# A change to a kernel

A Trainium2 kernel in Tile. Each change is traced through the code before it is run; then its result is given, and at the end why.

## The inputs

From the reference program:

~~~python
D_MODEL = 2048
BATCH = 1
SEQ = 256
DEPTH = 1
CTX_LEN = 256
GRID_W = 64
MIX_W = 2 * D_MODEL
SSD_W = MIX_W // 2
SSD_HEADS = 32
SSD_HEAD_DIM = SSD_W // SSD_HEADS
SSD_GROUPS = 8
SSD_STATE = 128
SSD_CHUNK = 128
CONV_W = 5
MLP_W = MIX_W - SSD_W
MLP_GROUPS = 16
MLP_GROUP_DIM = MLP_W // MLP_GROUPS
MLP_CHUNK = 128
GN = SSD_GROUPS * SSD_STATE
XBC_W = SSD_W + 2 * GN
DT_W = 2 * SSD_HEADS
IN_W = XBC_W + DT_W + SSD_W + 3 * MLP_W
EPS = 1e-6
kernel_name = "hybrid_ssd_chunkmlp_prefix_dit"
_drawn_inputs = setup_inputs
def setup_inputs(seed: int = 0) -> dict:
    key = jax.random.key(seed)
    ks = jax.random.split(key, 20)
    D = D_MODEL
    nrm = jax.random.normal
    x = nrm(ks[0], (BATCH, SEQ, D), jnp.float32)
    c = nrm(ks[1], (BATCH, D), jnp.float32)
    ctx = nrm(ks[2], (BATCH, CTX_LEN, D), jnp.float32)
    c_ctx = nrm(ks[3], (D,), jnp.float32)
    w_ada = nrm(ks[4], (DEPTH, D, 3 * D), jnp.float32) * (0.5 * D ** -0.5)
    b_ada = 0.01 * nrm(ks[5], (DEPTH, 3 * D), jnp.float32)
    g_pre = 1.0 + 0.05 * nrm(ks[6], (DEPTH, D), jnp.float32)
    g_post = 1.0 + 0.05 * nrm(ks[7], (DEPTH, D), jnp.float32)
    w_in = nrm(ks[8], (DEPTH, D, IN_W), jnp.float32) * D ** -0.5
    conv_w = nrm(ks[9], (DEPTH, CONV_W, XBC_W), jnp.float32) * CONV_W ** -0.5
    conv_b = 0.01 * nrm(ks[10], (DEPTH, XBC_W), jnp.float32)
    u_dt = jax.random.uniform(ks[11], (DEPTH, 2, SSD_HEADS), jnp.float32)
    dt0 = jnp.exp(u_dt * (np.log(0.1) - np.log(0.001)) + np.log(0.001))
    dt_bias = dt0 + jnp.log(-jnp.expm1(-dt0))
    a_log = jnp.log(jax.random.uniform(ks[12], (DEPTH, 2, SSD_HEADS), jnp.float32, 1.0, 16.0))
    d_skip = 1.0 + 0.1 * nrm(ks[13], (DEPTH, SSD_HEADS), jnp.float32)
    g_ssd = 1.0 + 0.05 * nrm(ks[14], (DEPTH, SSD_W), jnp.float32)
    g_v = 1.0 + 0.05 * nrm(ks[15], (DEPTH, MLP_W), jnp.float32)
    w_s = nrm(ks[16], (DEPTH, MLP_GROUPS, MLP_CHUNK, MLP_CHUNK), jnp.float32) * (0.5 * MLP_CHUNK ** -0.5)
    b_s = 1.0 + 0.05 * nrm(ks[17], (DEPTH, MLP_GROUPS, MLP_CHUNK), jnp.float32)
    g_mlp = 1.0 + 0.05 * nrm(ks[18], (DEPTH, MLP_W), jnp.float32)
    w_out = nrm(ks[19], (DEPTH, MIX_W, D), jnp.float32) * MIX_W ** -0.5
    return {"x": x, "c": c, "ctx": ctx, "c_ctx": c_ctx, "w_ada": w_ada, "b_ada": b_ada,
            "g_pre": g_pre, "g_post": g_post, "w_in": w_in, "conv_w": conv_w, "conv_b": conv_b,
            "dt_bias": dt_bias, "a_log": a_log, "d_skip": d_skip, "g_ssd": g_ssd, "g_v": g_v,
            "w_s": w_s, "b_s": b_s, "g_mlp": g_mlp, "w_out": w_out}
def setup_inputs(seed=0):
    import zlib
    import numpy as np
    out = dict(_drawn_inputs(seed))
    spreads = {}
    factors = {'ctx': 5.583,
     'c_ctx': 5.269,
     'b_ada': 4.933,
     'g_post': 3.74,
     'conv_b': 8.0,
     'd_skip': 5.914,
     'g_ssd': 5.385,
     'g_v': 8.0,
     'b_s': 6.198,
     'g_mlp': 5.461}
    for name, (base, spread) in spreads.items():
        noise = np.random.default_rng([zlib.crc32(name.encode()), seed]).standard_normal(out[name].shape)
        drawn = base * np.exp(spread * noise) if base else spread * noise
        out[name] = __import__('jax').numpy.asarray(drawn.astype(out[name].dtype))
    for name, factor in factors.items():
        out[name] = (out[name] * factor).astype(out[name].dtype)
    return out
~~~

## The kernel

This version passes the check below. Parts that the changes do not touch are left out, as marked.

~~~python
from contextlib import ExitStack
import concourse.bass as bass
import concourse.tile as tile
from concourse import mybir
from concourse.masks import make_identity
from concourse._compat import with_exitstack
F32 = mybir.dt.float32
F32R = mybir.dt.float32r
BF16 = mybir.dt.bfloat16
AF = mybir.ActivationFunctionType
ALU = mybir.AluOpType
PSUM = bass.MemoryType.PSUM
P = 128
D = 2048
KT = D // P
TOK = 512
EPS = 1e-6
NGRP = 8
FIRST = (0, 1, 2, 3, 12, 13, 15)
REST = tuple(i for i in range(32) if i not in FIRST)
NST = len(FIRST)
WST = 64 + NST * P
WH = 64 + 3 * P
NSING = 4
KD = 12
XROW = ((6, 7, 8, 9), (10, 11, 12, 13, 14), (), (), (), (), (), (15,))
LAST = (-1, 4, 5, 0, 1, 2, 3, 6)
WSSD = (0, 1, 2, 3, 4, 12, 5, 6, 13, 7, 8, 14, 9, 10, 15, 11)
C_BADA, C_GPRE, C_GSSD, C_GMLP, C_BS, C_CW, C_CB, C_GPOST, NPC = 0, 48, 64, 80, 96, 112, 272, 304, 320
def _tile_order():
    order = []
    for g in range(NGRP):
        order += [2 * g, 2 * g + 1, 16 + g, 24 + g]
    return order
@with_exitstack
def tile_hybrid_ssd_mlp(
    ctx: ExitStack,
    tc: tile.TileContext,
    xch: bass.AP,
    xtok: bass.AP,
    ccols: bass.AP,
    crow: bass.AP,
    wada: bass.AP,
    pcols: bass.AP,
    dtp: bass.AP,
    dskip: bass.AP,
    gv: bass.AP,
    wst: bass.AP,
    wxbc: bass.AP,
    wlat: bass.AP,
    wsp: bass.AP,
    wout: bass.AP,
    out: bass.AP,
):
    nc = tc.nc
    ORDER = _tile_order()
    def mkpool(**kw):
        return tc.tile_pool(reuse_waits="tile", **kw)
    cpool = ctx.enter_context(mkpool(name="cpool", bufs=1))
    hpool = ctx.enter_context(mkpool(name="hpool", bufs=1))
    wp = {}
    def load_raw(src, name):
        raw = wp["raw"].tile([P, 2048], F32, tag="raw", name=name)
        nc.sync.dma_start(raw, src)
        return raw
    def split(raw, n, name):
        hi = wp["spl"].tile([P, n], F32R, tag="hi", name=f"hi_{name}")
        lo = wp["spl"].tile([P, n], F32R, tag="lo", name=f"lo_{name}")
        nc.scalar.copy(hi, raw)
        nc.vector.tensor_tensor(lo, raw, hi.bitcast(F32), op=ALU.subtract)
        return hi, lo
    ypad = ctx.enter_context(mkpool(name="ypad", bufs=1, side="right"))
    ypad.tile([P, 120], F32, name="ypad")
    ypool = ctx.enter_context(mkpool(name="ypool", bufs=1, side="right"))
    y = ypool.tile([P, 4, 2, 512], F32, tag="big16", name="y")
    st = ExitStack()
    stx = st.enter_context(mkpool(name="stx", bufs=1, side="right"))
    wp["spl"] = st.enter_context(mkpool(name="spl0", bufs=3, side="right"))
    st2 = st.enter_context(mkpool(name="st2", bufs=2, side="right"))
    st3 = st.enter_context(mkpool(name="st3", bufs=3, side="right"))
    stp = st.enter_context(mkpool(name="stp", bufs=1, side="right"))
    wp["raw"] = st.enter_context(mkpool(name="raw0", bufs=6, side="right"))
    pc = cpool.tile([P, NPC], F32, name="pc")
    nc.scalar.dma_start(pc[:, 0:C_GSSD], pcols[:, 0:C_GSSD])
    ident = cpool.tile([P, P], F32, name="ident")
    make_identity(nc, ident)
    ones = cpool.tile([P, P], F32, name="ones")
    nc.vector.memset(ones, 1.0)
    def tri(pool, name, sgn, strict):
        t = pool.tile([P, P], F32, name=name)
        nc.gpsimd.memset(t, 1.0)
        nc.gpsimd.affine_select(
            out=t, in_=t, pattern=[[sgn, P]], compare_op=ALU.is_gt if strict else ALU.is_ge,
            fill=0.0, base=0, channel_multiplier=-sgn,
        )
        return t
    tri_le = tri(cpool, "tri_le", 1, False)
    tri_ge = tri(cpool, "tri_ge", -1, False)
    tri_lt = tri(cpool, "tri_lt", 1, True)
    tri_gt = tri(cpool, "tri_gt", -1, True)
    dsk = cpool.tile([P, 32], F32, name="dsk")
    hab = stp.tile([P, KT, 2, 2], F32, name="hab")
    bab = stp.tile([P, KT, 2], F32, name="bab")
    nc.vector.tensor_scalar(bab[:, :, 0], pc[:, C_BADA + 16 : C_BADA + 32], 1.0, None, op0=ALU.add)
    nc.vector.tensor_copy(bab[:, :, 1], pc[:, C_BADA : C_BADA + 16])
    gate = cpool.tile([P, 32], F32, name="gate")
    nc.gpsimd.memset(gate, 0.0)
    cpool.tile([P, 64], F32, name="cpad")
    hhi = [hpool.tile([P, TOK], F32R, name=f"hhi{k}") for k in range(KT)]
    hlo = [hpool.tile([P, TOK], F32R, name=f"hlo{k}") for k in range(KT)]
    def mm3(ps, whi, wlo, k, start, stop, lat_only=False):
        s = slice(256, 512) if lat_only else slice(0, 512)
        nc.tensor.matmul(ps, lhsT=whi, rhs=hhi[k][:, s], start=start, stop=False)
        nc.tensor.matmul(ps, lhsT=whi, rhs=hlo[k][:, s], start=False, stop=False)
        nc.tensor.matmul(ps, lhsT=wlo, rhs=hhi[k][:, s], start=False, stop=stop)
    def bc(ap, axis, n):
        u = ap.unsqueeze(axis)
        shp = list(u.shape)
        shp[axis] = n
        return u.to_broadcast(shp)
    def yseg(j):
        return y[:, j % 4, j // 4]
# ... lines 123 to 125 left out
    slot = (1, 2, 0, 3)
# ... lines 127 to 129 left out
    at = yseg(0)[:, 256:512].rearrange("p (t h) -> p t h", t=4)
    fold = yseg(7)[:, 256:320]
    nc.vector.tensor_reduce(fold, ident.rearrange("p (g m) -> p m g", g=2), axis=mybir.AxisListType.X, op=ALU.add)
    acp = ctx.enter_context(mkpool(name="acp", bufs=2, space=PSUM))
    sps = ctx.enter_context(mkpool(name="sps", bufs=6, space=PSUM))
    def spt(shape, name):
        return sps.tile(shape, F32, tag="s", name=name)
    xT = stx.tile([P, KT, TOK], F32, name="xT")
    epsc = stp.tile([P, 1], F32, name="epsc")
    nc.vector.memset(epsc, EPS)
    sc = stp.tile([P, KT, 32], F32, name="sc")
    nc.vector.memset(sc, 0.0)
    sc2 = stp.tile([P, KT, 2], F32, name="sc2")
    nc.sync.dma_start(sc2, ccols)
    sqr = st3.tile([P, WST], F32, tag="wst", name="sqr")[:, 0:512], stp.tile([P, 512], F32, name="sqf")
    cb, cbj = (yseg(2), yseg(3)), yseg(0)
    part = {}
    sel = stp.tile([P, 4, 32], F32, name="sel")
# ... lines 148 to 150 left out
    UNITS = [(kt,) for kt in range(NSING)] + [(m, m + 1) for m in range(NSING, KT, 2)]
    def ada_place(ci):
        if ci < 2 * NSING:
            return ci // 2, 64, 8 * (ci % 2), 8
        return (ci - 2 * NSING) // 4 + NSING, 128, 4 * (ci % 4 - 1), 4
    def ada_load(*cs):
        for ci in cs:
            if ci >= 2 * NSING and ci % 4 == 3:
                ada_load2(ci)
            else:
                ada_raw[ci] = load_raw(wada[ci], f"ada_{ci}")
    ada_ps = {}
    def ada_rows(c):
        u, k0 = c // 2, 8 * (c % 2)
        if k0 == 0:
            ada_ps[u] = spt([P, 512], f"psada{u}")
        ps = ada_ps[u]
        raw = ada_raw.pop(c)
        for kk in range(8):
            g = kk % 4
            nc.tensor.matmul(ps[32 * g : 32 * g + 32, 0:256], lhsT=sc[:, k0 + kk, :], rhs=raw[:, kk * 256 : (kk + 1) * 256],
                             start=k0 == 0 and kk < 4, stop=k0 > 0 and kk >= 4)
    def ada_keep(u):
        cp = st2.tile([P, 256], F32, tag="cp", name=f"adac{u}")
        nc.vector.tensor_copy(cp, ada_ps[u][:, 0:256])
        ada_ps[u] = cp, ada_ps[u][:, 256:260]
    def ada_sum(u):
        cp, pt = ada_ps[u]
        for q in range(2):
            nc.tensor.matmul(pt[:, 2 * q : 2 * q + 2], lhsT=cp[:, q * P : (q + 1) * P], rhs=sel[:, 0, 0:2],
                             start=True, stop=True)
    def ada_one(u):
        pt = ada_ps.pop(u)[1]
        for q in range(2):
            nc.scalar.activation(hab[:, u, q, :], pt[:, 2 * q : 2 * q + 2], AF.Identity, bias=bab[:, u, q : q + 1])
    def ada_mm(ci):
        u, n, k0, nk = ada_place(ci)
        if k0 == 0:
            ada_ps[u] = spt([P, 512], f"psada{u}")
        ps = ada_ps[u]
        raw = ada_raw.pop(ci)
        for kk in range(nk):
            k = k0 + kk
            for g in range(4):
                o = (kk * 4 + g) * n
                nc.tensor.matmul(ps[32 * g : 32 * g + 32, 0:n], lhsT=sc[:, k, :], rhs=raw[:, o : o + n],
                                 start=k == 0, stop=k == (KT if u < NSING else KD) - 1)
    def ada_part(u, i):
        q, v = divmod(i, 2)
        if i == 0:
            part[u] = ada_raw.pop(4 * u - 2 * NSING), st2.tile([P, 4, 2], F32, tag="part", name=f"part{u}")
        raw, acc = part[u]
        nc.vector.scalar_tensor_tensor(cbj, raw[:, q * 512 : (q + 1) * 512], 1.0, cb[v], op0=ALU.mult, op1=ALU.mult,
                                       accum_out=acc[:, q, v : v + 1])
    def ada_bias(u):
        acc = part[u][1]
        m = UNITS[u][0]
        if u == len(UNITS) - 1:
            nc.vector.memset(pc[:, C_GSSD : C_GSSD + 1], 0.0)
            nc.vector.memset(dsk[:, 0:1], 0.0)
        nc.vector.tensor_tensor(acc, acc, bc(bab[:, m : m + 2].rearrange("p k q -> p (k q)"), 2, 2), op=ALU.add)
    def ada_fin(u):
        ps = ada_ps.pop(u)
        n = 64 * len(UNITS[u])
        tr = st2.tile([P, 128], F32, tag="row", name=f"adat{u}")
        nc.vector.transpose(tr[:, 0:n], ps[:, 0:n])
        m = UNITS[u][0]
        b = part.pop(u)[1] if u in part else bc(bab[:, m], 2, 2)
        nc.vector.tensor_tensor(hab[:, m : m + n // 64].rearrange("p k q v -> p (k q) v"),
                                tr[:, 0:n].rearrange("p (q r) -> p q r", r=32)[:, :, 0:2], b, op=ALU.add)
    ET = mybir.EngineType
# ... lines 222 to 224 left out
    def wst_load(kt):
        w = st3.tile([P, WST], F32, tag="wst", name=f"wst{kt}")
        nc.sync.dma_start(w, wst[kt])
        wraw[kt] = w
# ... lines 229 to 231 left out
    def ada_load2(c):
        ada_raw[c] = raw = wp["raw"].tile([P, 2048], F32, tag="raw", name=f"ada_{c}")
        for hf in range(2):
            nc.sync.dma_start(raw[:, hf * 1024 : (hf + 1) * 1024], wada[c][:, hf * 1024 : (hf + 1) * 1024])
    ada_load2(1)
    wraw[0] = st3.tile([P, WST], F32, tag="wst", name="wst0")
# ... lines 238 to 246 left out
    def warm(*ns):
        for n in ns:
            nc.tensor.matmul(psw[:, 0:n], lhsT=ones, rhs=ones[:, 0:1].to_broadcast([P, n]), start=True, stop=True)
    warm(512, 512, 512)
    pcv = [acp.tile([P, 512], F32, tag="acc", name=f"pscb{v}") for v in range(2)]
# ... lines 252 to 276 left out
    rc = stp.tile([P, KT], F32, name="rc")
# ... lines 278 to 286 left out
    for i in range(6):
        psx.append(spt([P, 512], f"psx{i}") if i < 4 else acp.tile([P, 512], F32, tag="acc", name=f"psx{i}"))
# ... lines 289 to 291 left out
    def split_hi(kt, a=0, b=WST):
        if a == 0:
            sp0[kt] = (wp["spl"].tile([P, WST + 64], F32R, tag="hi", name=f"hi_st{kt}"),
                       wp["spl"].tile([P, WST - 64], F32R, tag="lo", name=f"lo_st{kt}"))
        nc.scalar.copy(sp0[kt][0][:, 64 + a : 64 + b], wraw[kt][:, a:b])
    def split_dt(kt):
        hi = sp0[kt][0]
        nc.vector.tensor_tensor(hi[:, 0:64], wraw[kt][:, 0:64], hi[:, 64:P].bitcast(F32), op=ALU.subtract)
    def split_lo(kt, a=64, b=WST):
        hi, lo = sp0[kt]
        nc.vector.tensor_tensor(lo[:, a - 64 : b - 64], wraw[kt][:, a:b], hi[:, 64 + a : 64 + b].bitcast(F32), op=ALU.subtract)
    def scale_x(kt):
        nc.vector.scalar_tensor_tensor(xT[:, kt, :], xT[:, kt, :], pc[:, C_GPRE + kt : C_GPRE + kt + 1], rb,
                                       op0=ALU.mult, op1=ALU.mult)
    def make_h(kt, i):
        t = (hhi[kt], xT[:, kt, :])[i]
        for v, s in enumerate((slice(256, 512), slice(0, 256))):
            nc.scalar.activation(t[:, s], xT[:, kt, s], AF.Identity, bias=hab[:, kt, 1, v : v + 1],
                                 scale=hab[:, kt, 0, v : v + 1])
    def make_hs(kt, i):
        a, b = hab[:, kt, 0], hab[:, kt, 1]
        t = (hhi[kt], xT[:, kt, :])[i]
        nc.scalar.activation(t[:, 256:512], xT[:, kt, 256:512], AF.Identity, bias=b[:, 0:1], scale=a[:, 0:1])
        nc.vector.tensor_scalar(t[:, 0:256], xT[:, kt, 0:256], a[:, 1:2], b[:, 1:2], op0=ALU.mult, op1=ALU.add)
    def make_hl(kt):
        nc.vector.tensor_tensor(hlo[kt], xT[:, kt, :], hhi[kt].bitcast(F32), op=ALU.subtract)
    def dt_tok():
        nc.scalar.copy(zdt, psdt)
        ps = spt([P, 4, 64], "pstok")
        for t in range(4):
            nc.tensor.matmul(ps[:, slot[t], :], lhsT=zdt[:, t * P : (t + 1) * P], rhs=fold, start=True, stop=True)
        nc.vector.tensor_tensor(zt.rearrange("p (t h) -> p t h", t=4), ps, bc(dtc, 1, 4), op=ALU.add)
    def row_steps(kt):
        m = [("m", i) for i in range(-1, NST)]
# ... lines 326 to 356 left out
    STEPS = {"a": ada_mm, "f": ada_fin, "v": lambda ui: ada_part(*ui), "b": ada_bias, "r": ada_rows, "x": scale_x, "e": make_hl, "s": lambda ni: make_hs(*ni), "k": ada_keep, "g": ada_sum, "o": ada_one,
             "h": lambda ni: make_h(*ni), "c": split_hi, "c1": lambda n: split_hi(n, 0, WH), "c2": lambda n: split_hi(n, WH), "d": split_dt, "l": split_lo,
             "l1": lambda n: split_lo(n, 64, WH), "l2": lambda n: split_lo(n, WH)}
    def dt_mm(kt, low):
        nc.tensor.matmul(psdt, lhsT=sp0[kt][0][:, 0:P], rhs=(hhi, hlo)[low][kt], start=kt == 0 and not low,
                         stop=kt == KT - 1 and bool(low))
    def step(kt, what, i):
        if what in STEPS:
            STEPS[what](i)
        elif what == "z":
            nc.vector.tensor_copy(zq[i], psx[4 + i])
        elif what == "t":
            dt_tok()
        elif i < 0:
            dt_mm(kt, 0)
            if kt == KT - 1:
                dt_mm(kt, 1)
        elif what == "w":
            dt_mm(kt, 1)
        elif what in "pq":
            whi, wlo = sp0[kt]
            wh = whi[:, (i + 1) * P : (i + 2) * P]
            if what == "p":
                nc.tensor.matmul(psx[i], lhsT=wh, rhs=hhi[kt], start=kt == 0, stop=False)
                nc.tensor.matmul(psx[i], lhsT=wlo[:, i * P : (i + 1) * P], rhs=hhi[kt], start=False, stop=False)
            else:
                nc.tensor.matmul(psx[i], lhsT=wh, rhs=hlo[kt], start=False, stop=False)
        else:
            whi, wlo = sp0[kt]
            mm3(psx[i], whi[:, (i + 1) * P : (i + 2) * P], wlo[:, i * P : (i + 1) * P], kt,
                kt == 0 and i < 6, kt == KT - 1 and i != 3, ORDER[FIRST[i]] >= 24)
    split_hi(0, 0, WH)
    scale_x(0)
# ... lines 390 to 399 left out
    for kt in range(KT):
        cs = (2 * kt + 6, 2 * kt + 7) if kt + 3 < KT else ()
        q = 0 if kt < NSING - 2 or kt % 2 else 2
        ada_load(*cs[:q])
        if kt < KT - 2:
            wst_load(kt + 2)
        ada_load(*cs[q:])
        for what, i in row_steps(kt):
            step(kt, what, i)
        if kt == KT - 3:
            nc.sync.dma_start(dtc, dtp[0:1].partition_broadcast(P))
# ... lines 411 to 419 left out
    cv1 = cvs.enter_context(mkpool(name="cv1", bufs=1))
    cv2 = cvs.enter_context(mkpool(name="cv2", bufs=2))
    cv3 = cvs.enter_context(mkpool(name="cv3", bufs=3))
    stream = [wxbc[i] for i in range(len(REST))] + [wlat[i] for i in range(64)]
    stream += [wout[16 + j] for j in range(16)] + [wout[j] for j in WSSD]
    hold = {2 * (len(stream) - 16 + n) + hf: 4 * (j - 12) + 2 * hf
# ... lines 426 to 428 left out
    def load_to(n):
        while pos[0] < min(n, len(stream)):
            raws[pos[0]] = load_raw(stream[pos[0]], f"w{pos[0]}")
            pos[0] += 1
    def raw_half(u):
        load_to(u // 2 + 3)
        return raws[u // 2][:, (u % 2) * 1024 : (u % 2 + 1) * 1024]
    def split_hi(u):
        raw = raw_half(u)
        hi = wp["spl"].tile([P, 1024], F32R, tag="hi", name=f"hi_w{u}")
        nc.scalar.copy(hi, raw)
        halves[u] = (hi, None)
    def split_lo(u):
        hi = halves[u][0]
        lo = wp["spl"].tile([P, 1024], F32R, tag="lo", name=f"lo_w{u}")
        nc.vector.tensor_tensor(lo, raw_half(u), hi.bitcast(F32), op=ALU.subtract)
        halves[u] = (hi, lo)
    def split_to(n):
        while pos[1] < min(n, 2 * len(stream)):
            u = pos[1]
            raw = raw_half(u)
            if u in hold:
                for q in range(2):
                    rq, t = raw[:, q * 512 : (q + 1) * 512], hold[u] + q
                    nc.scalar.copy(hhi[t], rq)
                    nc.vector.tensor_tensor(hlo[t], rq, hhi[t].bitcast(F32), op=ALU.subtract)
            else:
                halves[u] = split(raw, 1024, f"w{u}")
            pos[1] += 1
    def half(u):
        if pos[1]:
            split_to(u + 4)
        else:
            later(0.1, lambda: split_hi(u + 3))
            later(1.4, lambda: split_lo(u + 3))
        return halves.pop(u)
# ... lines 465 to 467 left out
    def later(dt, fn):
        queue.append((now[0] + dt, seq[0], fn))
        seq[0] += 1
    def pump(dt=0.0, flush=False):
        now[0] += dt
        while True:
            due = [q for q in queue if flush or q[0] <= now[0]]
            if not due:
                return
            q = min(due)
            queue.remove(q)
            q[2]()
    done = {}
    def conv_tile(i, src, d0, ds):
# ... lines 482 to 486 left out
        T = {}
        def tap0():
            if ch < 16:
                o = cv3.tile([P, n], F32, tag="xs", name=f"xbc{i}")
            else:
                o = cv2.tile([P, n], F32, tag="cs" if lat else "bs", name=f"xbc{i}")
            nc.scalar.activation(o, src, AF.Identity, bias=pc[:, C_CB + i : C_CB + i + 1], scale=cw[:, 2:3])
            T["o"] = o
        def taps():
# ... lines 496 to 498 left out
            for k in (0, 1, 3, 4):
                s = k - 2
                parts = [(o4, src4, 64)]
                if not lat:
                    parts.append((o[:, 0:256], src[:, 0:256], 256))
                for (a, z, w) in parts:
                    o0, o1 = max(0, -s), w - max(0, s)
                    ao = a[..., o0:o1]
                    zi = z[..., o0 + s : o1 + s]
                    nc.vector.scalar_tensor_tensor(ao, zi, cw[:, k : k + 1], ao, op0=ALU.mult, op1=ALU.add)
        def silu():
            nc.scalar.activation(T["o"], T["o"], AF.Silu)
            done[i] = T["o"]
        later(d0, tap0)
        later(d0 + 0.9, taps)
        later(d0 + ds, silu)
    dtt = cv1.tile([P, 4, 64], F32, name="dtt")
    ed = cv1.tile([P, 384], F32, name="ed")
    acol = yseg(7)[:, 384:512].rearrange("p (a h) -> p a h", a=4)
    arow = yseg(6)[0:32].rearrange("p (a q) -> p a q", a=4)
    acs = drp.tile([32, 4 * P], F32, name="acs")
    eu = ed.rearrange("p (u h) -> p u h", h=32)
    def wctx(t, d):
        return eu[:, 4 + t if d == 0 else t]
    def wlt(d):
        return eu[:, 3 - d]
    eac = ed[:, 192:320].rearrange("p (c d h) -> p c d h", c=2, d=2)
    eat = ed[:, 320:384].rearrange("p (d h) -> p d h", d=2)
    def dt_all():
        nc.scalar.activation(A, A, AF.Exp)
        nc.vector.scalar_tensor_tensor(e, zt, -1.0, zt, op0=ALU.mult, op1=ALU.min)
        split_hi(0)
        nc.scalar.activation(e, e, AF.Exp)
        split_lo(0)
        split_hi(1)
        nc.vector.tensor_scalar(s1, e, 2.0, None, op0=ALU.add)
        nc.vector.reciprocal(s1, s1)
        split_hi(2)
        nc.vector.tensor_tensor(s1, s1, e, op=ALU.mult)
        nc.vector.tensor_tensor(s2, s1, s1, op=ALU.mult)
        nc.vector.tensor_scalar(pl, s2, 2.0 / 15.0, None, op0=ALU.mult)
        split_lo(1)
        for m in (13, 11, 9, 7, 5, 3):
            nc.vector.scalar_tensor_tensor(pl, pl, 2.0 / m, s2, op0=ALU.add, op1=ALU.mult)
        nc.vector.scalar_tensor_tensor(pl, pl, 2.0, s1, op0=ALU.add, op1=ALU.mult)
        nc.vector.scalar_tensor_tensor(dtt.rearrange("p t h -> p (t h)"), zt, 0.0, pl, op0=ALU.max, op1=ALU.add)
        nc.vector.scalar_tensor_tensor(at, dtt, -1.0, bc(A, 1, 4), op0=ALU.mult, op1=ALU.mult)
        split_lo(2)
    def dt_decay():
        psd = spt([P, 384], "psd")
        pu = psd.rearrange("p (u h) -> p u h", h=32)
        a8 = at.rearrange("p t (d h) -> p (t d) h", d=2)
        terms = [
            (tri_lt, slice(0, 3), slice(3, 8, 2)),
            (tri_gt, slice(3, 6), slice(0, 5, 2)),
            (ones, slice(1, 5, 3), slice(3, 5)),
            (tri_le, slice(6, 9, 2), slice(0, 7, 6)),
            (tri_ge, slice(7, 10, 2), slice(1, 8, 6)),
            (ones, slice(10, 12), slice(0, 8, 7)),
        ]
        for n, (m, dst, src) in enumerate(terms):
            nc.tensor.matmul(pu[:, dst, :], lhsT=m, rhs=a8[:, src, :], start=n == 0, stop=n == len(terms) - 1)
        nc.scalar.activation(ed, psd, AF.Exp)
    def dt_weights():
        d8 = dtt.rearrange("p t (d h) -> p (t d) h", d=2)
        nc.vector.tensor_tensor(eu[:, 0:3], eu[:, 0:3], d8[:, 3:8:2], op=ALU.mult)
        nc.vector.tensor_tensor(eu[:, 3:6], eu[:, 3:6], d8[:, 0:5:2], op=ALU.mult)
    def dt_rows():
        psa = spt([32, 4, P], "psa")
        for d in range(2):
            for c in range(2):
                nc.tensor.matmul(psa[:, d * 2 + c, :], lhsT=at[:, 3 * c, d * 32 : (d + 1) * 32],
                                 rhs=tri_le if d == 0 else tri_ge, start=True, stop=True)
        nc.scalar.copy(arow, psa)
    def dt_out():
        nc.gpsimd.dma_start(acs, arow.rearrange("h a q -> h (a q)"))
        row_load(0)
    def dt_cols():
        pst = spt([P, 4, 32], "pst")
        for a in range(4):
            nc.tensor.transpose(pst[:, a, :], arow[:, a, :], ident[0:32, 0:32])
        nc.scalar.mul(acol, pst, -1.0)
    rows_ = {}
    def row_load(g):
        if g >= NGRP:
            return
        R = cv1.tile([P, 4, 2, 2, P], F32, tag="R", name=f"R{g}")
        nc.gpsimd.dma_start(R.rearrange("p h d c q -> p (h d c q)"),
                            acs[4 * g : 4 * g + 4, :].rearrange("h x -> (h x)").unsqueeze(0).partition_broadcast(P))
        rows_[g] = R
    gs_ = {}
    def hp(ap):
        return ap.rearrange("p (h q) -> p h q", h=4)
    def by_pe(g, what):
        return g == 0 or g == NGRP - 1 and what != "x0"
    def turn(T, src, nm):
        nc.vector.transpose(T.rearrange("p (b g c) -> p g b c", b=4, g=4), src.rearrange("p (g b c) -> p g b c", g=4, b=4))
        D = drt.tile([64, 1024], F32, tag="D", name=f"D{nm}")
        nc.sync.dma_start(D.rearrange("(b g a) (i c) -> (a i) (b g) c", b=4, g=4, c=32),
                            T.rearrange("p (u c) -> p u c", c=32))
        return D
    def turned(dst, D):
        for b in range(4):
            nc.sync.dma_start(dst[32 * b : 32 * b + 32].rearrange("p (u c) -> p u c", c=32),
                                D[16 * b : 16 * b + 16, :].rearrange("u (i c) -> i u c", c=32))
    def ssd_x(g, xi):
        S = gs_.setdefault(g, {})
        if xi == 0:
            S["xk"] = cv2.tile([P, 2, 4, P], F32, tag="xk", name=f"xk{g}")
        xt = done.pop(4 * g + xi)
        if not by_pe(g, f"x{xi}"):
            T = cv2.tile([P, 512], F32, tag="tt", name=f"tx{g}{xi}")
            S["Dx", xi] = turn(T, xt, f"x{g}{xi}")
            return
        p = spt([P, 4, P], f"ptx{g}{xi}")
        for t in range(4):
            nc.tensor.transpose(p[:, t, :], xt[:, t * P : (t + 1) * P], ident)
        S["ptx", xi] = p
    def ssd_xc(g, xi):
        xk = gs_[g]["xk"][:, xi]
        if by_pe(g, f"x{xi}"):
            nc.scalar.copy(xk, gs_[g]["ptx", xi])
        else:
            turned(xk.rearrange("p t c -> p (t c)"), gs_[g]["Dx", xi])
    def xtok_(g, t):
        return gs_[g]["xk"][:, :, t].rearrange("p x (h q) -> p x h q", h=2)
    def hx(ap):
        return ap.rearrange("p (x h q) -> p x h q", x=2, h=2)
    def hb(ap):
        return bc(ap.rearrange("p (x h) -> p x h", x=2), 3, 64)
    def ssd_w(g):
        S = gs_[g]
        h4 = slice(4 * g, 4 * g + 4)
        xw = cv1.tile([P, 2, 2, 256], F32, tag="xw", name=f"xw{g}")
        for t in range(2):
            for d in range(2):
                nc.gpsimd.tensor_tensor(hx(xw[:, t, d, :]), xtok_(g, t), hb(wctx(t, d)[:, h4]), op=ALU.mult)
        S["xw"] = xw
    def ssd_wl(g):
        h4 = slice(4 * g, 4 * g + 4)
        xl = cv1.tile([P, 2, 256], F32, tag="xl", name=f"xl{g}")
        for d in range(2):
            nc.gpsimd.tensor_tensor(hx(xl[:, d, :]), xtok_(g, 2 + d), hb(wlt(d)[:, h4]), op=ALU.mult)
        gs_[g]["xl"] = xl
    def ssd_b(g):
        bt = done[4 * g + 2]
        S = gs_.setdefault(g, {})
        S["bk"] = cv1.tile([P, 4, P], F32, tag="bk", name=f"bk{g}")
        if not by_pe(g, "b"):
            T = cv2.tile([P, 512], F32, tag="tt", name=f"tb{g}")
            S["Db"] = turn(T, bt, f"b{g}")
            return
        p = spt([P, 4, P], f"ptb{g}")
        for t in range(4):
            nc.tensor.transpose(p[:, t, :], bt[:, t * P : (t + 1) * P], ident)
        S["ptb"] = p
    def ssd_bc(g):
        bk = gs_[g]["bk"]
        if by_pe(g, "b"):
            nc.scalar.copy(bk, gs_[g]["ptb"])
        else:
            turned(bk.rearrange("p t c -> p (t c)"), gs_[g]["Db"])
    def ssd_d(g, c, h2):
        R = rows_[g]
        for h in (h2, h2 + 1):
            for d in range(2):
                nc.scalar.activation(R[:, h, d, c, :], R[:, h, d, c, :], AF.Identity,
                                     bias=acol[:, 2 * d + c, 4 * g + h : 4 * g + h + 1])
    def ssd_min(g, c):
        R = rows_[g]
        if c == 0:
            gs_.setdefault(g, {})["E"] = cv1.tile([P, 2, 4, P], F32, tag="E", name=f"E{g}")
        nc.vector.tensor_tensor(gs_[g]["E"][:, c], R[:, :, 0, c, :], R[:, :, 1, c, :], op=ALU.min)
        if c == 1:
            later(12 if g == 4 else 0, lambda: row_load(g + 1))
    def ssd_e(g):
        E = gs_[g]["E"]
        nc.scalar.activation(E, E, AF.Exp)
    def plan_d(d0, g, step):
        if g < NGRP:
            for n in range(4):
                later(d0 + n * step, lambda n=n: ssd_d(g, n // 2, 2 * (n % 2)))
    def plan_e(d0, g):
        if g < NGRP:
            later(d0, lambda: ssd_min(g, 0))
            later(d0 + 0.7, lambda: ssd_min(g, 1))
            later(d0 + 2, lambda: ssd_e(g))
    def ssd_cb(g):
        S = gs_[g]
        bt, ct = done[4 * g + 2], done[4 * g + 3]
        pcb = spt([P, 2, P], f"pcb{g}")
        for c in range(2):
            nc.tensor.matmul(pcb[:, c, :], lhsT=bt[:, 256 + c * P : 384 + c * P], rhs=ct[:, c * P : (c + 1) * P],
                             start=True, stop=True)
        S["pcb"] = pcb
    def ssd_cbm(g):
        S = gs_[g]
        cbf = cv1.tile([P, 2, P], F32, tag="cbf", name=f"cbf{g}")
        cbb = cv1.tile([P, 2, P], F32, tag="cbb", name=f"cbb{g}")
        nc.vector.tensor_tensor(cbb, S["pcb"], bc(tri_ge, 1, 2), op=ALU.mult)
        nc.vector.tensor_tensor(cbf, S["pcb"], bc(tri_le, 1, 2), op=ALU.mult)
        S["cbf"], S["cbb"] = cbf, cbb
    def ssd_states(g):
        S = gs_[g]
        bk, xw, xl = S["bk"], S["xw"], S["xl"]
        psc = spt([P, 2, 256], f"psc{g}")
        for t in range(2):
            nc.tensor.matmul(psc, lhsT=bk[:, t, :], rhs=xw[:, t], start=t == 0, stop=t == 1)
        psl = spt([P, 2, 256], f"psl{g}")
        for d in range(2):
            nc.tensor.matmul(psl[:, d, :], lhsT=bk[:, 2 + d, :], rhs=xl[:, d, :], start=True, stop=True)
        S["psc"], S["psl"] = psc, psl
    def ssd_hc(g):
        S = gs_[g]
        S["hs"] = cv1.tile([P, 2, 2, 256], F32, tag="hs", name=f"hs{g}")
        nc.scalar.copy(S["hs"].rearrange("p c d x -> p (c d) x")[:, 0:4:3, :], S["psc"])
    def ssd_hd(g):
        hs, h4 = gs_[g]["hs"], slice(4 * g, 4 * g + 4)
        for d in range(2):
            c = 1 - d
            nc.gpsimd.tensor_tensor(hp(hs[:, c, d, :]), hp(hs[:, 1 - c, d, :]), bc(eat[:, d, h4], 2, 64), op=ALU.mult)
    def ssd_hl(g):
        S = gs_[g]
        for d in range(2):
            hd = S["hs"][:, 1 - d, d, :]
            nc.vector.tensor_tensor(hd, S["psl"][:, d, :], hd, op=ALU.add)
    def ssd_mb(g, c):
        S = gs_[g]
        M = cv1.tile([P, 4, P], F32, tag="M", name=f"M{g}{c}")
        nc.gpsimd.tensor_tensor(M, bc(S["cbb"][:, c, :], 1, 4),
                                bc(dtt[:, 3 * c, 32 + 4 * g : 36 + 4 * g], 2, P), op=ALU.mult)
        S["M"] = M
    def ssd_m(g, c):
        S = gs_[g]
        E, M = S["E"], S["M"]
        for h in range(4):
            nc.vector.scalar_tensor_tensor(M[:, h, :], S["cbf"][:, c, :], dtt[:, 3 * c, 4 * g + h : 4 * g + h + 1],
                                           M[:, h, :], op0=ALU.mult, op1=ALU.add)
        nc.vector.tensor_tensor(E[:, c], M, E[:, c], op=ALU.mult)
    def yg(g, c):
        return y[:, g // 2, c, (g % 2) * 256 : (g % 2 + 1) * 256]
    def ssd_sk(g):
        for c in range(2):
            nc.gpsimd.tensor_tensor(hx(yg(g, c)), xtok_(g, 2 + c), hb(dsk[:, 4 * g : 4 * g + 4]), op=ALU.mult)
    def ssd_o(g):
        S = gs_[g]
        ct, hs = done[4 * g + 3], S["hs"]
        S["pso"] = [spt([P, 2, 256], f"pso{g}{c}") for c in range(2)]
        for c in range(2):
            nc.tensor.matmul(S["pso"][c], lhsT=ct[:, c * P : (c + 1) * P], rhs=hs[:, c], start=True, stop=True)
    def ssd_yo(g, c):
        S = gs_[g]
        h4 = slice(4 * g, 4 * g + 4)
        yo = cv1.tile([P, 2, 256], F32, tag=f"yo{c}", name=f"yo{g}{c}")
        nc.vector.tensor_tensor(yo.rearrange("p d (h q) -> p d h q", h=4),
                                S["pso"][c].rearrange("p d (h q) -> p d h q", h=4),
                                bc(eac[:, c, :, h4], 3, 64), op=ALU.mult)
        S["yo", c] = yo
    def ssd_ya(g, c):
        yo = gs_[g]["yo", c]
        for d in range(2):
            nc.gpsimd.tensor_tensor(yg(g, c), yg(g, c), yo[:, d, :], op=ALU.add)
    def ssd_yd(g):
        S = gs_[g]
        E, xk = S["E"], S["xk"]
        ps = spt([P, 2, 2, P], f"psy{g}")
        for c in range(2):
            for q in range(2):
                for hh in range(2):
                    h = 2 * q + hh
                    nc.tensor.matmul(ps[64 * hh : 64 * hh + 64, c, q, :], lhsT=xk[:, q, 2 + c, hh * 64 : (hh + 1) * 64],
                                     rhs=E[:, c, h, :], start=True, stop=True)
        S["psy"] = ps
    def ssd_yc(g):
        S = gs_[g]
        S["yc"] = cv1.tile([P, 2, 2, P], F32, tag="M", name=f"yc{g}")
        if by_pe(g, "y"):
            nc.scalar.copy(S["yc"], S["psy"])
        else:
            S["Dy"] = turn(S["yc"].rearrange("p c q k -> p (c q k)"), S["psy"].rearrange("p c q k -> p (c q k)"), f"y{g}")
    def ssd_yt(g):
        S = gs_[g]
        if not by_pe(g, "y"):
            S["pty"] = cv1.tile([P, 2, 2, P], F32, tag="yo0", name=f"yz{g}")
            turned(S["pty"].rearrange("p c q k -> p (c q k)"), S["Dy"])
            return
        S["pty"] = spt([P, 2, 2, P], f"pty{g}")
        for c in range(2):
            for q in range(2):
                nc.tensor.transpose(S["pty"][:, c, q, :], S["yc"][:, c, q, :], ident)
    def ssd_yf(g):
        ya = y[:, g // 2, :, (g % 2) * 256 : (g % 2 + 1) * 256]
        nc.vector.tensor_tensor(ya, ya, gs_[g]["pty"].rearrange("p c q k -> p c (q k)"), op=ALU.add)
    LAND = 4.5
    def plan_tile(i, src, d0=0.0, ds=5.2, tx=7.0, tw=1.5, late=0.0, td=0.0):
        g, r = divmod(i, 4)
        conv_tile(i, src, d0, ds)
        lx, lb, ly = (0.7 if by_pe(g, w) else LAND for w in (f"x{r}", "b", "y"))
        if lx == LAND:
            tw = max(tw, 2 * LAND + 3)
        if lb == LAND:
            late = max(late, 17.0 if i == 15 else 14.0)
        if r < 2:
            later(d0 + tx, lambda: ssd_x(g, r))
            later(d0 + tx + lx, lambda: ssd_xc(g, r))
        if r == 1:
            late_w = lx == LAND
            later(d0 + tx + tw, lambda: ssd_w(g))
            later(d0 + tx + tw + (3 if late_w else 0), lambda: ssd_wl(g))
            later(d0 + tx + tw + (6 if late_w else 3), lambda: ssd_sk(g))
        if r == 2:
            later(d0 + tx, lambda: ssd_b(g))
            later(d0 + tx + lb, lambda: ssd_bc(g))
        if r == 3:
            d0 += late
            for t, fn in [(6, ssd_cb), (6, ssd_states), (6.9, ssd_cbm), (7.6, lambda g: ssd_mb(g, 0)), (8, ssd_hc),
                          (8.7, ssd_hd), (9.4, ssd_hl), (9.5, lambda g: ssd_m(g, 0)), (11.2, lambda g: ssd_mb(g, 1)),
                          (12, ssd_o), (12.2, lambda g: ssd_m(g, 1)), (13.9, lambda g: ssd_yo(g, 0)),
                          (14.5, lambda g: ssd_yo(g, 1)), (14.7, lambda g: ssd_ya(g, 0)), (15.3, lambda g: ssd_ya(g, 1)),
                          (16 + td, ssd_yd), (16.9 + td, ssd_yc),
                          (16.9 + td + (1.7 if ly < 1 else LAND + 3), ssd_yt), (18.6 + td + (0.7 if ly < 1 else 2 * LAND + 6), ssd_yf)]:
                later(d0 + t, lambda fn=fn: fn(g))
            plan_d(d0 + 11, g + 1, 1.5)
            plan_e(d0 + 17, g + 1)
    dt_all()
    later(7.5, dt_rows)
    later(8, dt_decay)
    later(8.1, dt_out)
    later(9, dt_weights)
    later(9.2, dt_cols)
    later(2.5, lambda: nc.scalar.copy(zq[2], psx[6]))
    plan_tile(0, psx[0], 5, ds=7.5, tx=9.5)
    plan_tile(1, psx[1], 12.5, ds=8.5, tx=12.3)
    plan_tile(2, psx[2], 23.5, ds=7.5, tx=11.5)
    plan_tile(3, psx[3], 29, ds=5, late=2)
    plan_d(17, 0, 1.3)
    plan_e(22.5, 0)
    plan_tile(12, zq[0], 63, ds=7, tx=9)
    plan_tile(13, zq[1], 80, ds=7, tx=12.5)
    for n, i in enumerate(REST):
        lat = ORDER[i] >= 24
        ps = acp.tile([P, 256 if lat else 512], F32, tag="acc", name=f"psx{i}")
        for hf in range(2):
            whi, wlo = half(2 * n + hf)
            for kk in range(8):
                k = 8 * hf + kk
                w = slice(kk * P, (kk + 1) * P)
                mm3(ps, whi[:, w], wlo[:, w], k, k == 0, k == KT - 1, lat)
                if kk % 2:
                    pump(0.65 if lat else 1.3)
        if i < 8:
            plan_tile(i, ps, ds=7, tx=11.5 if i == 4 else 9, tw=12, late=10)
        else:
            plan_tile(i, ps, td=1.3 if i < 12 else 0)
        if i == 14:
            plan_tile(15, zq[2], 8, late=10)
    ssq = cpool.tile([P, 3, 2, 4], F32, name="ssq")
    rr = cpool.tile([P, 3, 2], F32, name="rr")
    def rms(i):
        nc.vector.tensor_reduce(rr[:, i, :], ssq[:, i], axis=mybir.AxisListType.X, op=ALU.add)
        nc.vector.tensor_scalar(rr[:, i, :], rr[:, i, :], 1.0 / D, EPS, op0=ALU.mult, op1=ALU.add)
        nc.scalar.activation(rr[:, i, :], rr[:, i, :], AF.Sqrt)
        nc.vector.reciprocal(rr[:, i, :], rr[:, i, :])
    lt = ExitStack()
    gs = ExitStack()
    L_ = {}
    def open_lat():
        cvs.close()
        L_["big"] = ctx.enter_context(mkpool(name="big", bufs=2, side="right"))
        L_["lt2"] = lt.enter_context(mkpool(name="lt2", bufs=2))
        gsp = gs.enter_context(mkpool(name="gsp", bufs=1))
        L_["vt"] = L_["big"].tile([P, 4, 2, 512], F32, tag="b16", name="vt")
        L_["cb2"] = gsp.tile([P, D], F32, name="cb2")
        L_["junk2"] = gsp.tile([P, D], BF16, name="junk2")
        nc.gpsimd.dma_start(L_["cb2"], crow.partition_broadcast(P))
        nc.scalar.activation(L_["cb2"], L_["cb2"], AF.Silu)
    def gate_tile(j):
        raw = load_raw(wada[2 * KT + j], f"gate{j}")
        nc.vector.scalar_tensor_tensor(L_["junk2"], raw, 1.0, L_["cb2"], op0=ALU.mult, op1=ALU.mult,
                                       accum_out=gate[:, j : j + 1])
    def gate_bcast():
        gs.close()
        gp = ctx.enter_context(mkpool(name="gp", bufs=1, side="right"))
        G = gp.tile([P, D], F32, name="G")
        L_["G"] = G
        nc.vector.tensor_tensor(gate[:, 0:16], gate[:, 0:16], pc[:, C_BADA + 32 : C_BADA + 48], op=ALU.add)
        nc.vector.tensor_tensor(gate[:, 0:16], gate[:, 0:16], pc[:, C_GPOST : C_GPOST + 16], op=ALU.mult)
        gt = gp.tile([P, 32], F32, name="gt")
        nc.vector.transpose(gt, gate)
        row = drp.tile([16, P], F32, name="grow")
        for a in range(4):
            nc.gpsimd.dma_start(row[:, 32 * a : 32 * a + 32], gt[32 * a : 32 * a + 16])
        nc.gpsimd.dma_start(G, row.rearrange("j p -> (j p)").unsqueeze(0).partition_broadcast(P))
    def lat_t(kind, j4):
        src = (L_["vt"] if kind == 2 else y)[:, j4]
        T = L_["lt2"].tile([P, 1024], F32, tag="gw", name=f"T{kind}{j4}").rearrange("p (u c) -> p u c", c=P)
        for tk in range(2):
            nc.vector.transpose(T[:, 4 * tk : 4 * tk + 4].rearrange("p u c -> p (u c)"), src[:, tk])
        dst = src.rearrange("p t (j c) -> p (t j) c", c=P)
        for a in range(4):
            for b in range(4):
                nc.gpsimd.dma_start(dst[32 * b : 32 * b + 32, :, 32 * a : 32 * a + 32],
                                    T[32 * a : 32 * a + 32, :, 32 * b : 32 * b + 32])
    def lat_split(kind, j):
        src = (L_["vt"] if kind == 2 else y)[:, j // 4, :, (j % 4) * P : (j % 4 + 1) * P]
        if j % 4 == 0:
            L_["gc"] = L_["lt2"].tile([P, 4], F32, tag="gc", name=f"gc{kind}{j}")
            gcol = (C_GMLP if kind == 2 else C_GSSD) + j
            nc.vector.tensor_copy(L_["gc"], halves[max(halves)][0][:, 0:4].bitcast(F32))
            nc.vector.tensor_copy(L_["gc"], pc[:, gcol : gcol + 4])
        if kind == 2:
            hi, lo = hhi[j][:, 0:256], hlo[j][:, 0:256]
        else:
            hi, lo = L_["yah"][:, j, :], L_["yal"][:, j, :]
        hi, lo = (t.rearrange("p (t c) -> p t c", t=2) for t in (hi, lo))
        gc = L_["gc"][:, j % 4 : j % 4 + 1]
        nc.scalar.mul(hi, src, gc)
        nc.vector.scalar_tensor_tensor(lo, src, gc, hi.bitcast(F32), op0=ALU.mult, op1=ALU.subtract)
    def lat_v(j4, pa):
        for tk in range(2):
            nc.scalar.copy(L_["vt"][:, j4, tk], pa[tk])
            sqj = L_["lt2"].tile([P, 512], BF16, tag="sqj", name=f"sqv{j4}{tk}")
            nc.scalar.activation(sqj, pa[tk], AF.Square, accum_out=ssq[:, 0, tk, j4 : j4 + 1])
        if j4 == 3:
            rms(0)
    def lat_vn(j4):
        cols = slice(j4 * 512, (j4 + 1) * 512)
        gw = L_["lt2"].tile([P, 1024], F32, tag="gw", name=f"gw{j4}")
        gvb, ws = gw[:, 0:512], gw[:, 512:1024].rearrange("p (g q) -> p g q", g=4)
        nc.gpsimd.dma_start(gvb, gv[:, cols].partition_broadcast(P))
        nc.gpsimd.dma_start(ws, wsp[:, 4 * j4 : 4 * j4 + 4, :])
        for tk in range(2):
            vb = L_["vt"][:, j4, tk]
            nc.vector.scalar_tensor_tensor(vb, vb, rr[:, 0, tk : tk + 1], gvb, op0=ALU.mult, op1=ALU.mult)
        L_["ws"] = ws
    def lat_sg(j4):
        ws = L_["ws"]
        L_["sg"] = []
        for tk in range(2):
            p = spt([P, 512], f"psg{j4}{tk}")
            for gi in range(4):
                g = 4 * j4 + gi
                nc.tensor.matmul(p[:, gi * P : (gi + 1) * P], lhsT=ws[:, gi, :],
                                 rhs=L_["vt"][:, j4, tk, gi * P : (gi + 1) * P], start=True, stop=True)
            L_["sg"].append(p)
    def lat_u(j4, pa):
        for tk in range(2):
            ub = L_["lt2"].tile([P, 512], F32, tag="uz", name=f"ub{j4}{tk}")
            nc.scalar.copy(ub, pa[tk])
            p = L_["sg"][tk]
            for gi in range(4):
                g = 4 * j4 + gi
                s = slice(gi * P, (gi + 1) * P)
                nc.vector.scalar_tensor_tensor(L_["vt"][:, j4, tk, s], p[:, s],
                                               pc[:, C_BS + g : C_BS + g + 1], ub[:, s], op0=ALU.add, op1=ALU.mult)
    def lat_z(kind, j4, pa):
        src = (L_["vt"] if kind == 2 else y)[:, j4]
        if kind == 3 and j4 == 0:
            L_["yah"] = L_["big"].tile([P, KT, 256], F32R, tag="b16", name="yah")
            L_["yal"] = L_["big"].tile([P, KT, 256], F32R, tag="b16", name="yal")
        for tk in range(2):
            sz = L_["lt2"].tile([P, 512], F32, tag="uz", name=f"sz{kind}{j4}{tk}")
# ... lines 961 to 963 left out
            sqj = L_["lt2"].tile([P, 512], BF16, tag="sqj", name=f"sq{kind}{j4}{tk}")
            nc.scalar.activation(sqj, tb, AF.Square, accum_out=ssq[:, kind - 1, tk, j4 : j4 + 1])
        if j4 == 3:
            rms(kind - 1)
    base = 2 * len(REST)
    for blk in range(16):
        kind, j4 = divmod(blk, 4)
        if blk == 0:
            pa = [acp.tile([P, 512], F32, tag="acc", name="pa00"), spt([P, 512], "pa01")]
        elif blk % 2 == 0:
            pa = [acp.tile([P, 512], F32, tag="acc", name=f"pa{blk}{tk}") for tk in range(2)]
# ... lines 975 to 979 left out
        for u in range(8):
            whi, wlo = half(base + blk * 8 + u)
            for kk in range(2):
# ... lines 983 to 989 left out
                pump(1.3)
            if blk == 0 and u == 7:
                pump(flush=True)
                man.close()
                pos[1] = max(halves) + 1
                open_lat()
            if 1 <= blk < 9 and u % 4 == 1:
                gate_tile((blk - 1) * 2 + u // 4)
        if kind == 0:
# ... lines 999 to 1010 left out
    def oproj(hf, banks, order):
        live = {}
        for (j, tk, b) in order:
            u = base + hf * 32 + 2 * (WSSD.index(j) if hf else j) + b // 2
            if u not in live:
                live[u] = half(u)
            whi, wlo = live[u]
# ... lines 1018 to 1023 left out
            nc.tensor.matmul(p, lhsT=yh[:, t], rhs=wlo[:, w], start=False, stop=False)
            nc.tensor.matmul(p, lhsT=yl[:, t], rhs=whi[:, w], start=False, stop=hf == 0 and j == 15)
            pump(0.68)
    def ofinish(tk, b, c0=0, n=512, own=None):
        t = slice(tk * P, (tk + 1) * P)
        p = bk1[tk * 4 + b][:, c0 : c0 + n] if own is None else own
        for j in range(12, 16):
            wh, wl = (h[4 * (j - 12) + b][:, c0 : c0 + n] for h in (hhi, hlo))
            nc.tensor.matmul(p, lhsT=yah[:, j, t], rhs=wh, start=own is not None and j == 12, stop=False)
            nc.tensor.matmul(p, lhsT=yah[:, j, t], rhs=wl, start=False, stop=False)
            nc.tensor.matmul(p, lhsT=yal[:, j, t], rhs=wh, start=False, stop=j == 15)
    plain = [(j, tk, b) for j in range(16) for b2 in (0, 2) for tk in range(2) for b in (b2, b2 + 1)]
    bk0 = [acp.tile([P, 512], F32, tag="acc", name=f"pm{i}") if i < 2 else spt([P, 512], f"pm{i}") for i in range(8)]
# ... lines 1037 to 1041 left out
    ob = ypool.tile([P, 2, D], F32, tag="big16", name="ob")
    oss = op1.tile([P, 2, 5], F32, name="oss")
    ro = op1.tile([P, 2], F32, name="ro")
# ... lines 1045 to 1047 left out
    bk1 = [acp.tile([P, 512], F32, tag="acc", name=f"pq{i}") if i < 2 else spt([P, 512], f"pq{i}") for i in range(8)]
# ... lines 1049 to 1052 left out
    epso = op1.tile([P, 2], F32, name="epso")
# ... lines 1054 to 1056 left out
    def o_add(p, tk, c0, n):
        o = ob[:, tk, c0 : c0 + n]
        nc.vector.scalar_tensor_tensor(o, p, rr[:, 2, tk : tk + 1], o, op0=ALU.mult, op1=ALU.add)
    def o_sq(tk, i, c0, n):
        sqj = op2.tile([P, 512], BF16, tag="sqo", name=f"sqo{tk}{i}")
        nc.scalar.activation(sqj[:, 0:n], ob[:, tk, c0 : c0 + n], AF.Square, accum_out=oss[:, tk, i : i + 1])
    def o_gate(tk, c0, n):
        b, q = divmod(c0, 512)
        if q == 0:
            ogs[tk, b] = op2.tile([P, 512], F32, tag="og", bufs=5, name=f"og{tk}{b}")
        nc.vector.tensor_tensor(ogs[tk, b][:, q : q + n], ob[:, tk, c0 : c0 + n], L_["G"][:, c0 : c0 + n], op=ALU.mult)
    def o_sum(tk, b):
        o_add(bk1[tk * 4 + b], tk, 512 * b, 512)
        o_sq(tk, b, 512 * b, 512)
        o_gate(tk, 512 * b, 512)
    def o_rec(tk):
        nc.vector.reciprocal(ro[:, tk : tk + 1], ro[:, tk : tk + 1])
    def o_out(tk, b, q):
        cs = slice(b * 512, (b + 1) * 512)
        xb = xf[tk][:, cs]
        nc.vector.scalar_tensor_tensor(xb, ogs[tk, b], ro[:, tk : tk + 1], xb, op0=ALU.mult, op1=ALU.add)
        q.dma_start(out[tk * P : (tk + 1) * P, cs], xb)
# ... lines 1079 to 1082 left out
    pr = acp.tile([P, 512], F32, tag="acc", name="pr")[:, 0:256]
# ... lines 1084 to 1110 left out
    dg = op1.tile([P, P], F32, name="dg")
# ... lines 1112 to 1119 left out
_INS = ["xch", "xtok", "ccols", "crow", "wada", "pcols", "dtp", "dskip", "gv", "wst", "wxbc", "wlat", "wsp", "wout"]
_OUTS = [((256, 2048), "float32")]
def _layout(i):
# ... lines 1123 to 1153 left out
    xbc = wk[:, :, :4096].reshape(KT, P, 32, P)[:, :, order]
    a["wst"] = np.concatenate([wk[:, :, 4096:4160], xbc[:, :, list(FIRST)].reshape(KT, P, NST * P)], axis=2)
    a["wxbc"] = xbc[:, :, list(REST)].transpose(2, 1, 0, 3).reshape(len(REST), P, D)
    cols = {"z": 4160, "u": 6208, "v": 8256, "m": 10304}
    blocks = []
# ... lines 1159 to 1165 left out
def kernel(**inputs):
# ... lines 1167 to 1174 left out
    for name in _INS:
        a = _np.ascontiguousarray(laid[name])
        arrays[f"in_{name}_dram"] = a
        args.append(nc.dram_tensor(f"in_{name}_dram", a.shape, _mybir.dt.from_np(a.dtype), kind="ExternalInput").ap())
    for n, (shape, dtype) in enumerate(_OUTS):
        dt = _mybir.dt.from_np(_np.dtype(dtype))
        args.append(nc.dram_tensor(f"out_{n}_dram", shape, dt, kind="ExternalOutput").ap())
# ... lines 1182 to 1186 left out
~~~

## The check

Each version is built for the chip and then run in the instruction-level simulator with its race detector on. The run must end, and the outputs must be finite and agree with the reference within bounds. A version can fail by a data race, a semaphore race, a deadlock, NaN or inf, wrong values, a read of memory that it has not written, or a refusal by the build. The simulator fills memory that was never written with NaN and refuses most reads of bytes that still belong to an earlier tile. Tile gives a tile its slot at its first write; tiles of one tag take their slots in the order in which the code first writes them, while other ready work may be reordered; a deadlock over slots is found when the kernel is built.

## Change 1, to the kernel above

~~~diff
--- before.py
+++ after.py
@@ -17,7 +17,7 @@
 EPS = 1e-6
 NGRP = 8
 FIRST = (0, 1, 2, 3, 12, 13, 15)
-REST = tuple(i for i in range(32) if i not in FIRST)
+REST = tuple(i for i in range(28) if i not in FIRST) + (30, 28, 29, 31)
 NST = len(FIRST)
 WST = 64 + NST * P
 WH = 64 + 3 * P
@@ -590,7 +590,7 @@
     def hp(ap):
         return ap.rearrange("p (h q) -> p h q", h=4)
     def by_pe(g, what):
-        return g == 0 or g == NGRP - 1 and what != "x0"
+        return what in ("x1", "b") if g == 0 else g == NGRP - 1 and what in ("x1", "y")
     def turn(T, src, nm):
         nc.vector.transpose(T.rearrange("p (b g c) -> p g b c", b=4, g=4), src.rearrange("p (g b c) -> p g b c", g=4, b=4))
         D = drt.tile([64, 1024], F32, tag="D", name=f"D{nm}")
~~~

### Trace

1. The diff, hunk by hunk.
- Hunk 1: `REST` ends 30, 28, 29, 31 instead of 28, 29, 30, 31. It touches `a["wxbc"]`, the `REST` loop and group 7's plan times (tags bs, xs, xk, bk, tt, D, and `acol` inside `y`).
- Hunk 2: `by_pe` moves group 0's x0 and y, and group 7's b, from the TensorE transpose to `turn`/`turned`. It touches tags tt, D, M, yo0 and the delays `lx`, `lb`, `ly`, `late`.

2. Do weights still match tiles? `_layout` builds `xbc[:, :, list(REST)]` and the loop reads `half(2 * n + hf)` for `i = REST[n]`. Both use the same tuple, and `done` is keyed by `i`. Closed.

3. Clock. A full tile pumps 8 × 1.3 = 10.4 and a lat tile 5.2. Tiles end at 4: 10.4, 5: 20.8, 6: 31.2, 7: 36.4, 14: 83.2, 27: 192.4. The new tail is 30: 202.8, 28: 213.2, 29: 223.6, 31: 228.8.

4. Group 7.
- `ssd_b` runs at 209.8, after silu at 208.0. `ssd_bc` first writes `bk7` at 214.3. Group 6 has d0 = 192.4 + 14 = 206.4, so `ssd_states(6)` reads `bk6` at 212.4, before that single slot is needed.
- `xbc30` (bs, two slots) is written at 202.8 beside `xbc26`; `xbc22` was last read at 176.0.
- `xk7` is filled at 224.7 and 231.3, and `ssd_w(7)` reads it at 232.1.
- `ssd_sk(7)` overwrites the bytes of `acol` at 235.1; the last `ssd_d(7)` reads them at 206.4 + 11 + 4.5 = 221.9.
- `lb == LAND` gives `late` 14, so tile 31 has d0 = 242.8. The rest is drained in time order by `pump(flush=True)`, before `open_lat()` closes the pools. `yz6` is read at 240.0 and `yo70` is written at 256.7.
No inversion appears in this group.

5. Group 0, x0. Silu is at 12.5, `turn` at 14.5, `turned` at 19.0 and `ssd_w(0)` at 26.3. The next tt tile, `tx10`, comes at 21.9. Operands are SBUF for the VectorE transpose and SBUF or DRAM for the DMAs, all legal. D tiles overlap at most in pairs here (`Dy0` 47.9 to 55.4, `Dx20` from 53.8); the size of `drt` is not printed.

6. Group 0, y, with d0 = 29 + 2 = 31 and `ly = LAND`.
- `ssd_yc` at 47.9 transposes `psy0` from PSUM into `yc0` (tag M) on VectorE, a single PSUM input, and the DMA reads SBUF only. `M01` was last read at 43.2; `M10` follows at 58.0.
- `ssd_yt` at 31 + 16.9 + 7.5 = 55.4 now takes `cv1.tile(..., tag="yo0", name=f"yz{g}")`. `yo00` was last read at 45.7, so the slot is free.
- `ssd_yf(0)` reads `yz0` at 31 + 18.6 + 15 = 64.6.

7. Who next needs tag yo0, which has one slot (`cv1`, `bufs=1`)? Tile 7 is planned at 36.4 with `late = max(10, 14.0)`, so d0 = 50.4 and `ssd_yo(1, 0)` is due at 50.4 + 13.9 = 64.3. `pump` takes `min(due)`, so the write of `yo10` is traced at 64.3, before the read of `yz0` at 64.6. Both are `nc.vector.tensor_tensor`. The write needs the slot, and the slot is released only by the later read on the same engine. The Trainium skill, PSUM — Partial Sum Buffer, states that the VectorE queue is strict FIFO, so issued in this order the pair waits for ever.

8. Do other groups keep this order? Group 1 reads at 84.0 against `yo20` at 100.7. Group 2 reads at 121.7 against `yo30` at 122.1, group 3 at 141.8 against 147.5. Every other pair has the read first; only the new pair is inverted, by 0.3.

9. Can reordering lift `ssd_yf(0)`? Its data dependencies allow it: it needs `yz0` and `y[:, 0, :, 0:256]`, while `ssd_ya(1, 0)` comes at 65.1. The stretch lies before `man.close()`, and the lines that define `man` are left out, so whether this work is free to move cannot be read. The printed code places each instruction by hand with `later` and `pump`, and no printed line moves the read ahead.

10. Weighing. Steps 2, 4, 5 and 6 close: indices, first writes and operand legality hold, and no race or wrong value is found. The one fault is the slot cycle on yo0 between `ssd_yo(1, 0)` and `ssd_yf(0)` in VectorE program order. It would be met at build time, before anything else. It vanishes only if the scheduler hoists the read, and then the version passes. The forecast is a deadlock over the slot, with a pass as the second outcome.

Verdict before the run: it deadlocks (chance of passing: 38 in 100).

### Result

The version deadlocked.

~~~text
DeadlockException: Deadlock detected!
Tile w12_2460 (needed by I-2461, InstDMACopy from kernel.py::64) is waiting for a slot of tag 'raw' of pool 'rawp' (bufs=4); all of that tag's slots are held by w10_2236, w11_2369, w8_1977, w9_2116.
Tile yo10_2271 (needed by I-2272, InstTensorTensor from kernel.py::753) is waiting for a slot of tag 'yo0' of pool 'cv1' (bufs=1); all of that tag's slots are held by yz0_2139.
Tile psx14_2399 (needed by I-2400, InstMatmult from kernel.py::113) is waiting for a slot of tag 'acc' of pool 'acp' (bufs=2); all of that tag's slots are held by psx10_2159, psx11_2315.
If the tiles on a line above must be live at the same time, raise bufs= for their tag or give some of them another tag.
  line 1182, in kernel: with _tile.TileContext(nc) as tc:
~~~

## Trying a fix

Step 7 found it. The message says yo10, wanted at line 753, waits for tag yo0 of cv1 (bufs=1), held by yz0: ssd_yo(1, 0) is traced at 64.3, its releasing reader ssd_yf(0) at 64.6. The waits of w12 and psx14 follow. The read has to be planned earlier.

~~~diff
--- before.py
+++ after.py
@@ -817,5 +817,5 @@
                           (14.5, lambda g: ssd_yo(g, 1)), (14.7, lambda g: ssd_ya(g, 0)), (15.3, lambda g: ssd_ya(g, 1)),
                           (16 + td, ssd_yd), (16.9 + td, ssd_yc),
-                          (16.9 + td + (1.7 if ly < 1 else LAND + 3), ssd_yt), (18.6 + td + (0.7 if ly < 1 else 2 * LAND + 6), ssd_yf)]:
+                          (16.9 + td + (1.7 if ly < 1 else LAND + 3), ssd_yt), (18.6 + td + (0.7 if ly < 1 else 2 * LAND + 5), ssd_yf)]:
                 later(d0 + t, lambda fn=fn: fn(g))
             plan_d(d0 + 11, g + 1, 1.5)
~~~

The read of yz0 moves to 63.6, ahead of yo10 at 64.3, and still follows its DMAs at 55.4. Groups 1 to 6 read 1.0 earlier, still 8.2 after their ssd_yt, so the other pairs keep their order. No tile or byte is added. The remaining risk is a second fault in group 7, whose b transpose and late of 14 were hidden; the counted slots of bk, tt and sps all close there. Chance of passing: 83 in 100.

The patched version passed the check.

The run confirms that tracing the read ahead of the write cures the deadlock, in the simulator and not on a chip. The order is swapped and every hunk of the change stays; the new margin is 0.7, and groups 1 to 6 shift too, though their order was right. The two hunks were not tested apart.

## Why change 1 failed

By the check's rules, tiles of one tag are first written in code order, and `yo10` can take the one slot only when `yz0` has been read for the last time. Other ready work may be reordered, but the deadlock shows that this read was not lifted over the write traced before it on VectorE; the lines that hold this order are left out. Here the read therefore has to be traced first. Before the change `by_pe` was true for all of group 0: `pty0` lay in PSUM through `spt`, was read at 31 + 18.6 + 0.7 = 50.3, and never took `yo0`.

On a chip. The build stops while the instructions are being ordered, so no program exists and nothing reaches a chip.

The trace in hindsight. Step 7 decided it, by 0.3 on a one-slot tag. Step 9 rested on left-out lines (`man`); the deadlock settles its doubt, since the read was not lifted ahead of the write. Step 4's timing of group 7, which the first run could not show, is part of the patched version and passed the check. The same holds for group 0's x0 in step 5, though the size of `drt` stays unprinted.

To carry over. When a change reroutes a result into a tag with few slots, or delays its last read, compute the traced time of that read and of the first write of the tile that takes over its slot: the next tile of the tag with one slot. Check the pair for every group, above all where both instructions are on one engine.
